# Two-layer trunk: convolution mixer, latent attention, gated FFNs, final norm

A Trainium2 kernel in Tile, and a series of changes to it. Each change is traced through the code, then its result is given.

Activations lie transposed in eight `h` tiles of 512 tokens, and `Weights` streams 128x128 weight blocks in chunks of eight, splitting each into an F32R high and low part on the scalar and vector engines. Each weight product takes three matmuls (high-high, high-low, low-high) accumulated in PSUM, and many column pairs use a seven-product block scheme (`P1` to `P7`) whose weight sums and, in the FFN layers, activation sums need spare tiles from pool `W.extra`. `Norm` gathers squares, forms a reciprocal root in `sums` and broadcasts it to a full tile in `spread`. FFN tails are queued in `pend` and interleaved with matmuls by `work`. All ordering comes from tile dependencies and slot counts: three `wraw`, `whi` and `wlo` slots, four banks for each of `p0` and `p1`, eight `hid` and eight `h` slots.

## The inputs

The reference program's inputs, by name, type and shape:

~~~text
x: float32 [1, 512, 1024]
a_mix_norm: float32 [1, 1024]
a_w_in: float32 [1, 1024, 3072]
a_conv: float32 [1, 3, 1024]
a_w_out: float32 [1, 1024, 1024]
b_mix_norm: float32 [1, 1024]
b_w_dq: float32 [1, 1024, 512]
b_q_norm: float32 [1, 512]
b_w_uq: float32 [1, 512, 1536]
b_w_o: float32 [1, 1024, 1024]
kv_in_norm: float32 [1024]
w_dkv: float32 [1024, 320]
kv_norm: float32 [256]
w_ukv: float32 [256, 2048]
ffn_norm: float32 [2, 1024]
ffn_w_up: float32 [2, 1024, 5632]
ffn_conv: float32 [2, 3, 5632]
ffn_w_down: float32 [2, 2816, 1024]
final_norm: float32 [1024]
~~~

## The kernel

This version passes the check below.

~~~python
from contextlib import ExitStack
import numpy as np
import concourse.bass as bass
import concourse.tile as tile
from concourse import mybir
from concourse.masks import make_identity
from concourse._compat import with_exitstack
F32 = mybir.dt.float32
F32R = mybir.dt.float32r
AF = mybir.ActivationFunctionType
ALU = mybir.AluOpType
AX = mybir.AxisListType
P = 128
T = 512
D = 1024
KD = D // P
Q = T // 2
DFF = 2816
NFF = DFF // P
PARTS = [(0, 4), (4, 8), (8, 12), (12, 16), (16, 22)]
HID = 8
FFN = [[("p", 0), ("p", 1), ("Q", 2)], [("p", 0), ("p", 1), ("p", 2), ("p", 3)]]
for _l in range(2):
    FFN[_l] += [("Q", 4 + 2 * _i, _i // 2, 4 * (_i % 2), 4 * (_i % 2) + 4) for _i in range(6)]
    FFN[_l] += [("Q", 16, 3, 0, 2), ("Q", 18, 3, 2, 4), ("Q", 20, 3, 4, 6), ("D", 3, 6, 8)]
FFN[0] += [("E", 4)]
FFN[1] += [("R", 0), ("R", 1), ("E", 4)]
NH = 8
EPS = 1e-6
SCALE = 192 ** -0.5
CB = 8
NEG = -3.0e38
G_MIX, G_FFN, G_KV, G_B, G_Q, G_C = 0, 8, 24, 32, 40, 44
C_A = 46
C_F = C_A + 24
NV = C_F + 2 * 3 * 2 * NFF
ORDER = [("v", 0), ("v", 1), ("r", 0), ("p", 0), ("p", 1)]
for _h in range(NH):
    ORDER += [("s", _h)] + ([("a", _h - 1)] if _h else [("r", 1), ("t", 0)])
    if _h < 6:
        ORDER += [("p", _h + 2)]
    elif _h == 6:
        ORDER += [("w", 1, 4, 8)]
    else:
        ORDER += [("w", 2, 4, 6)]
    ORDER += [("t", _h)] if _h else []
    ORDER += {3: [("w", 0, 0, 4)], 4: [("w", 0, 4, 8)], 5: [("w", 1, 0, 4)], 6: [("w", 2, 0, 4)],
              7: [("w", 2, 6, 8)]}.get(_h, [])
ORDER += [("a", 7), ("w", 3, 0, 8)]
def slots(layer):
    out = []
    for what, *a in FFN[layer]:
        if what == "Q":
            out += [(p, a[0]) for p in ("P1", "P2", "P6", "P5", "P7")]
            if len(a) > 1:
                out.append(("D", *a[1:]))
            out += [("P4", a[0]), ("P3", a[0])]
        else:
            out.append((what, *a))
    return out
MIX = {2: [0, "P1", "P2", "P6", "P5", "P7", 1, "P4", "P3"], 6: ["P1", "P2", "P6", "P5", "P7", 0, "P4", "P3", 1]}
MIX[4] = MIX[2]
PROD = {"P1": ("W11", "B", True, 0), "P2": ("W12", "A", True, 2), "P6": ("S2", "B", False, 6),
        "P5": ("S1", "C", True, 4), "P7": ("S3", "B", False, 5), "P4": ("W22", "B", False, 7),
        "P3": ("S4", "C", False, 3)}
class Plan:
    def __init__(self):
        self.kinds, self.loads, self.part = [], [], []
    def plain(self, blocks):
        for b in blocks:
            self.part.append(b)
            if len(self.part) == CB:
                self.kinds.append(("plain", []))
                self.loads.append(self.part)
                self.part = []
    def cols(self, name, m, ks):
        self.plain((name, k, m) for k in ks)
    def prod(self, p, name, *cols):
        assert not self.part
        kind = PROD[p][0]
        new = {"W11": ["11", "21", "22"], "W12": ["12"]}.get(kind, [])
        self.kinds.append((kind, new))
        for r in new:
            row, half = int(r[0]) - 1, int(r[1]) - 1
            self.loads.append([(name, 2 * i + half, cols[row] + s) for s in range(2) for i in range(KD // 2)])
def plan():
    p = Plan()
    for k in range(KD):
        for t in (1, 2, 0):
            p.cols("win", t * KD, [k])
    for t in (1, 2, 0):
        p.cols("win", t * KD + 1, range(KD))
    for m in range(2, KD, 2):
        for what in MIX[m]:
            if what in (0, 1):
                p.cols("win", m + what, range(KD))
            else:
                p.prod(what, "win", KD + m, 2 * KD + m)
    for m in range(KD):
        p.cols("wout", m, range(KD))
    def ffn(layer):
        for what, j, *h in slots(layer):
            if what == "p":
                p.cols(f"up{layer}", j, range(KD))
                p.cols(f"up{layer}", NFF + j, range(KD))
            elif what == "D" or what == "E" and layer == 0:
                for m in range(*(h or (0, KD))):
                    p.cols(f"dn{layer}", m, range(*PARTS[j]))
            elif what == "E":
                for half in range(2):
                    for k in range(*PARTS[j]):
                        p.plain(("dn1", k, 4 * half + c) for c in range(4))
            elif what != "R":
                p.prod(what, f"up{layer}", j, NFF + j)
    ffn(0)
    for k in range(KD):
        p.plain(("wd", k, m) for m in range(3))
    for m in range(4):
        p.cols("wq", m, range(KD))
    for what, n, *ms in ORDER:
        if what == "v":
            for k in range(2):
                p.plain(("wv", k, m) for m in range(4 * n, 4 * n + 4))
        elif what == "r":
            for m in range(2):
                p.cols("rope", 2 * n + m, range(4))
        elif what == "p":
            p.cols("wk", n, range(2))
            p.cols("qn", n, range(4))
        elif what == "w":
            for m in range(*ms):
                p.cols("wo", m, (2 * n, 2 * n + 1))
    ffn(1)
    assert not p.part
    return p
class Weights:
    def __init__(self, nc, pool, src):
        self.nc, self.pool, self.src = nc, pool, src
        self.kinds = plan().kinds
        self.n = len(self.kinds)
        self.raw, self.ready, self.done, self.pos = 0, [], 0, 0
        self.first, self.group, self.extra = [], {}, None
    def tile(self, tag, d, pool=None, bufs=3):
        return (pool or self.pool).tile([P, CB * P], d, tag=tag, name=f"{tag}{self.raw}_{len(self.ready)}", bufs=bufs)
    def load(self, t, a=0, z=CB, by=None):
        s = slice(a * P, z * P)
        (by or self.nc.sync).dma_start(t[:, s], self.src[self.raw][:, s])
        if z == CB:
            self.raw += 1
        return t
    def raw_tile(self):
        return self.tile("wraw", F32)
    def spare(self, role):
        return self.tile("x" + role, F32, self.extra, 1)
    def split(self, raw, a=0, z=CB):
        if a == 0:
            pool, n = (self.extra, 1) if self.extra and len(self.ready) % 4 == 3 else (self.pool, 3)
            self.ready.append(tuple(self.tile(t, F32R, pool, n) for t in ("whi", "wlo")))
        hi, lo = (t[:, a * P:z * P] for t in self.ready[-1])
        raw = raw[:, a * P:z * P]
        self.nc.scalar.activation(hi, raw, AF.Copy)
        self.nc.vector.tensor_tensor(lo, raw, hi, op=ALU.subtract)
    def prepare(self):
        c = len(self.ready)
        (kind, new), g = self.kinds[c], self.group
        for r in new:
            g[r] = self.load(self.raw_tile() if r == "11" else self.spare(r))
        if kind == "plain":
            raw = self.first.pop(0) if self.first else self.load(self.raw_tile())
        elif kind == "W11":
            g["s3"] = self.spare("s3")
            self.add(g["s3"], g["11"], g["21"])
            raw = g["11"]
        elif kind == "S2":
            g["s2"] = self.spare("s2")
            self.add(g["s2"], g["s3"], g["22"])
            raw = g["s2"]
        elif kind == "S1":
            raw = g["21"]
            self.add_to(raw, g["22"])
        elif kind == "S3":
            raw = g["s3"]
        elif kind == "S4":
            raw = g["s2"]
            self.add_to(raw, g["12"])
        else:
            raw = g[kind[1:]]
        self.split(raw)
    def add(self, o, a, b):
        self.nc.vector.tensor_tensor(o, a, b, op=ALU.add)
    def add_to(self, a, b):
        self.nc.gpsimd.dma_start(a, b, accum_op=ALU.add)
    def ahead(self):
        while len(self.ready) < min(self.n, self.done + (4 if self.extra else 3)):
            self.prepare()
    def take(self, n=1):
        o = self.pos
        assert o + n <= CB and self.kinds[self.done][0] == "plain"
        self.ahead()
        hi, lo = self.ready[self.done]
        self.pos += n
        if self.pos == CB:
            self.pos, self.done = 0, self.done + 1
        return hi[:, o * P:(o + n) * P], lo[:, o * P:(o + n) * P]
    def chunk(self, kind):
        assert self.pos == 0 and self.kinds[self.done][0] == kind
        self.ahead()
        self.done += 1
        return self.ready[self.done - 1]
@with_exitstack
def trunk(ctx: ExitStack, tc: tile.TileContext, xT, wst, pvec, tabs, sign, gfin, out):
    nc = tc.nc
    V, S, G, PE = nc.vector, nc.scalar, nc.gpsimd, nc.tensor
    def open_(name, side):
        p = tc.tile_pool(name=name, bufs=1, side=side, reuse_waits="tile")
        return p, p.__enter__()
    def close(p):
        p[0].__exit__(None, None, None)
    cp = ctx.enter_context(tc.tile_pool(name="cp", bufs=1, side="left"))
    wp = ctx.enter_context(tc.tile_pool(name="wp", bufs=1, side="left"))
    ap_ = ctx.enter_context(tc.tile_pool(name="ap", bufs=1, side="left"))
    pp = ctx.enter_context(tc.tile_pool(name="pp", bufs=4, space=bass.MemoryType.PSUM))
    def pad(pool, n):
        pool.tile([P, n // 4], F32, name=nm("pad"), bufs=1)
    uid = [0]
    def nm(s):
        uid[0] += 1
        return f"{s}_{uid[0]}"
    turn_ = [0]
    def bank(tag=None):
        if tag is None:
            turn_[0] ^= 1
            tag = f"p{turn_[0]}"
        return pp.tile([P, T], F32, tag=tag, name=nm("ps"), bufs=4)
    W = Weights(nc, wp, wst)
    pad(ctx.enter_context(tc.tile_pool(name="rp", bufs=1, side="right")), 32)
    pad(ap_, 32)
    sg = ap_.tile([P, 1], F32, name="sg")
    ss = [ap_.tile([P, 8], F32, name=f"ss{tb}") for tb in range(4)]
    pv = cp.tile([P, NV], F32, name="pv")
    S.dma_start(pv[:, :G_FFN], pvec[:, :G_FFN])
    ident = cp.tile([P, P], F32, name="ident")
    make_identity(nc, ident)
    ones_f = cp.tile([P, P], F32, name="ones_f")
    nc.gpsimd.memset(ones_f, 1.0)
    ones = cp.tile([P, P], F32R, name="ones")
    V.tensor_copy(ones, ones_f)
    S.activation(ones_f, ones_f, AF.Copy)
    def col(c):
        return pv[:, c:c + 1]
    def mm3(ps, w, a, start, stop):
        (wh, wl), (ah, al, *halves) = w, a
        if halves:
            for b in range(2):
                o, p, q = (t[:, b * Q:b * Q + Q] for t in (ps, ah, al))
                PE.matmul(o, wh, p, start=start and b == 0, stop=False, skip_group_check=True)
                PE.matmul(o, wh, q, start=False, stop=False, skip_group_check=True)
                PE.matmul(o, wl, p, start=False, stop=stop, skip_group_check=True)
            return
        PE.matmul(ps, wh, ah, start=start, stop=False)
        PE.matmul(ps, wh, al, start=False, stop=False)
        PE.matmul(ps, wl, ah, start=False, stop=stop)
    def gemm(slabs, mid=None, tag=None):
        ps = bank(tag)
        n = len(slabs)
        for i, a in enumerate(slabs):
            if mid and i == n // 2:
                mid()
            mm3(ps, W.take(), a, i == 0, i == n - 1)
        return ps
    def pair(pool, tag, bufs):
        return (pool.tile([P, T], F32R, tag=tag + "H", name=nm(tag + "H"), bufs=bufs),
                pool.tile([P, T], F32R, tag=tag + "L", name=nm(tag + "L"), bufs=bufs))
    def split(pool, tag, bufs, src, gain=None):
        hi, lo = pair(pool, tag, bufs)
        if gain is None:
            S.activation(hi, src, AF.Copy)
            V.tensor_tensor(lo, src, hi, op=ALU.subtract)
        else:
            S.activation(hi, src, AF.Copy, scale=gain)
            V.scalar_tensor_tensor(lo, src, gain, hi, op0=ALU.mult, op1=ALU.subtract)
        return hi, lo
    def spread2(ps, parts):
        for b in range(2):
            for i, d in enumerate(parts):
                o, d = (t[:, b * Q:b * Q + Q] for t in (ps, d))
                PE.matmul(o, ones, d, start=i == 0 and b == 0, stop=i == 1, skip_group_check=True)
    padded = []
    def hidden(pool, n, src):
        o = split(pool, "hid", n, src)
        if pool not in padded:
            padded.append(pool)
            pad(pool, 320)
        return *o, True
    class Norm:
        def __init__(self):
            self.acc = ap_.tile([P, T], F32, tag="acc", name=nm("acc"), bufs=1)
            self.n = 0
        def add(self, src):
            if self.n == 0:
                S.activation(self.acc, src, AF.Square)
            else:
                sq = ap_.tile([P, T], F32, tag="sq", name=nm("sq"), bufs=2)
                S.activation(sq, src, AF.Square)
                V.tensor_tensor(self.acc, self.acc, sq, op=ALU.add)
            self.n += 1
        def sums(self, tag=None):
            hi, lo = (ap_.tile([P, T], F32R, tag="sq", name=nm("na"), bufs=2) for _ in range(2))
            S.activation(hi, self.acc, AF.Copy)
            V.tensor_tensor(lo, self.acc, hi, op=ALU.subtract)
            ps = bank(tag)
            spread2(ps, (hi, lo))
            c = ap_.tile([P, 16], F32, tag="nc", name=nm("nc"), bufs=2)
            d = ap_.tile([P, T], F32, tag="sq", name=nm("nd"), bufs=2)
            for b in range(4):
                bs = slice(b * P, b * P + P)
                V.tensor_tensor_reduce(out=d[:, bs], in0=ps[:, bs], in1=ident, scale=1.0, scalar=0.0,
                                       op0=ALU.mult, op1=ALU.add, accum_out=c[:, b:b + 1])
            v, t, r, e = (c[:, 4 * i:4 * i + 4] for i in range(4))
            V.tensor_scalar(v, v, 1.0 / (self.n * P), EPS, op0=ALU.mult, op1=ALU.add)
            S.activation(t, v, AF.Sqrt)
            V.reciprocal(r, t)
            V.tensor_tensor(t, v, r, op=ALU.mult)
            V.tensor_tensor(t, t, r, op=ALU.mult)
            V.tensor_scalar(t, t, -0.5, 1.5, op0=ALU.mult, op1=ALU.add)
            V.tensor_tensor(r, r, t, op=ALU.mult)
            rh = ap_.tile([P, 4], F32R, tag="nh", name=nm("nh"), bufs=2)
            S.activation(rh, r, AF.Copy)
            V.tensor_tensor(e, r, rh, op=ALU.subtract)
            self.d, self.r = [], ap_.tile([P, T], F32, tag="rstd", name=nm("rstd"), bufs=2)
            for x in (rh.bitcast(F32), e):
                d = ap_.tile([P, T], F32R, tag="sq", name=nm("nd"), bufs=2)
                for b in range(4):
                    V.tensor_scalar(d[:, b * P:b * P + P], ident, x[:, b:b + 1], None, op0=ALU.mult)
                self.d.append(d)
        def spread(self, tag=None):
            ps = bank(tag)
            spread2(ps, self.d)
            S.activation(self.r, ps, AF.Copy)
    def conv(pool, tag, src, c, step, bufs=2):
        o = pool.tile([P, T], F32, tag=tag, name=nm(tag), bufs=bufs)
        S.activation(o, src, AF.Copy, scale=col(c + 2 * step))
        V.scalar_tensor_tensor(o[:, 1:], src[:, :T - 1], col(c + step), o[:, 1:], op0=ALU.mult, op1=ALU.add)
        V.scalar_tensor_tensor(o[:, 2:], src[:, :T - 2], col(c), o[:, 2:], op0=ALU.mult, op1=ALU.add)
        return o
    def scaled(pool, tag, ps, r, bufs=2):
        o = pool.tile([P, T], F32, tag=tag, name=nm(tag), bufs=bufs)
        V.tensor_tensor(o, ps, r, op=ALU.mult)
        return o
    def start_x(xp):
        pad(xp, 192)
        x = [tuple(xp.tile([P, 8 * 256], F32R, tag="x" + t, name=nm("x" + t), bufs=KD // 2) for t in "HL")
             for _ in range(KD // 2)]
        pad(xp, 320)
        return x
    def slab(x, k, c):
        hi, lo = (t[:, (k % 2) * T:(k % 2) * T + T] for t in x[k // 2])
        S.activation(hi, h[k], AF.Copy, scale=col(c + k))
        V.scalar_tensor_tensor(lo, h[k], col(c + k), hi, op0=ALU.mult, op1=ALU.subtract)
        return hi, lo, True
    def product(p, x, a):
        kind, b, begins, xb = PROD[p]
        if b not in a:
            a[b] = bank("p0")
        ps, (wh, wl) = a[b], W.chunk(kind)
        for i in range(KD // 2):
            ah, al = (t[:, xb * Q:xb * Q + Q] for t in x[i])
            for s in range(2):
                w = slice((s * KD // 2 + i) * P, (s * KD // 2 + i) * P + P)
                o, z = ps[:, s * Q:s * Q + Q], i == KD // 2 - 1
                PE.matmul(o, wh[:, w], ah, start=begins and i == 0 and s == 0, stop=False, skip_group_check=True)
                PE.matmul(o, wl[:, w], ah, start=False, stop=False, skip_group_check=True)
                PE.matmul(o, wh[:, w], al, start=False, stop=z, skip_group_check=True)
    class Out:
        def __init__(self, pool, tag, bufs, fa, fb):
            self.ps, self.t, self.pool, self.tag, self.bufs, self.f = {}, [None, None], pool, tag, bufs, (fa, fb)
        def part(self, n, half):
            return self.t[n][:, :, half * Q:half * Q + Q]
        def keep(self, n, half):
            if self.t[n] is None:
                self.t[n] = self.pool.tile([P, 2, T], F32, tag=self.tag, name=nm(self.tag), bufs=self.bufs)
            S.activation(self.part(n, half), self.bank("B"), AF.Copy)
        def bank(self, b):
            return self.ps[b].rearrange("p (s t) -> p s t", s=2)
        def out(self, n, half, b=None):
            o, f = self.part(n, half), self.f[n]
            if f is not None:
                f = bass.AP(f.tensor, f.offset + half * Q, [f.ap[0], [0, 2], [1, Q]])
            if b:
                V.tensor_tensor(o, self.bank(b), o, op=ALU.add)
            src = o if b else self.bank("B")
            if n:
                V.scalar_tensor_tensor(o, src, -1.0, f, op0=ALU.mult, op1=ALU.mult)
            elif f is not None:
                V.tensor_tensor(o, src, f, op=ALU.mult)
    def xsums(x, i, c0, room=None):
        q = Q
        v, w = (room() if room else W.spare(t) for t in (("s3", "s2"), ("12", "22"))[i % 2])
        for k in (2 * i, 2 * i + 1):
            S.activation(v[:, (k % 2) * T:(k % 2) * T + T], h[k], AF.Copy, scale=col(c0 + k))
        x11, x12, x21, x22 = (v[:, b * q:b * q + q] for b in range(4))
        t1, t3, n2, t4 = (w[:, b * q:b * q + q] for b in range(4))
        V.tensor_tensor(t1, x11, x12, op=ALU.subtract)
        V.tensor_tensor(t3, x22, x12, op=ALU.subtract)
        V.scalar_tensor_tensor(n2, t1, -1.0, x22, op0=ALU.mult, op1=ALU.subtract)
        V.scalar_tensor_tensor(t4, n2, -1.0, x21, op0=ALU.mult, op1=ALU.subtract)
        hi, lo = (t[:, 4 * q:] for t in x[i])
        S.activation(hi, w, AF.Copy)
        V.tensor_tensor(lo, w, hi, op=ALU.subtract)
    fin, r = [], {}
    def residual(half):
        tp = [bank() for _ in range(4)]
        for tb in range(4):
            for k in range(4):
                PE.transpose(tp[tb][:, k * P:k * P + P], h[4 * half + k][:, tb * P:tb * P + P], ident)
        for tb in range(4):
            r[tb, half] = ap_.tile([P, T], F32, tag="h", name=nm("r"), bufs=KD)
            S.activation(r[tb, half], tp[tb], AF.Copy)
    def ffn(fp, layer, x, rstd, last, late=()):
        q = Q
        hid, pend, acc, first = {}, [], {}, []
        hg = [(*(t[:, (k % 2) * T:(k % 2) * T + T] for t in x[k // 2]), True) for k in range(KD)]
        def work(n):
            for _ in range(min(n, len(pend))):
                pend.pop(0)()
        def tail(j, g, u):
            def conv1(src, n):
                c = C_F + layer * 6 * NFF + n * NFF + j
                o = bank("p1")
                S.activation(o, src, AF.Copy, scale=col(c + 4 * NFF))
                V.scalar_tensor_tensor(o[:, 1:], src[:, :T - 1], col(c + 2 * NFF), o[:, 1:], op0=ALU.mult, op1=ALU.add)
                V.scalar_tensor_tensor(o[:, 2:], src[:, :T - 2], col(c), o[:, 2:], op0=ALU.mult, op1=ALU.add)
                return o
            def one():
                sg = fp.tile([P, T], F32, tag="sg", name=nm("sg"), bufs=1)
                S.activation(sg, conv1(g, 0), AF.Silu)
                cell.append(sg)
            def two():
                o = conv1(u, 1)
                V.tensor_tensor(o, o, cell[0], op=ALU.mult)
                hid[j] = hidden(fp, HID, o)
            cell = []
            pend.extend([one, two])
        def pair(j, pss):
            xs = fp.tile([P, 2, T], F32, tag="xs", name=nm("xs"), bufs=3)
            for n in range(2):
                V.tensor_tensor(xs[:, n], pss[n], rstd[0], op=ALU.mult)
            tail(j, xs[:, 0], xs[:, 1])
        def after(p, j):
            a = acc[j]
            if p == "P1":
                a.keep(0, 0)
            elif p == "P6":
                a.keep(0, 1)
            elif p == "P7":
                if ("Q", j) in FFN[layer]:
                    a.keep(1, 1)
                    work(len(pend))
                else:
                    work(len(pend))
                    a.keep(1, 1)
                a.out(0, 0, "A")
                a.out(1, 1, "C")
            elif p == "P4":
                a.out(1, 0)
            elif p == "P3":
                a.out(0, 1, "C")
                for s in range(2):
                    tail(j + s, a.t[0][:, s], a.t[1][:, s])
        def step(part, m):
            ps = gemm([hid[j] for j in range(*PARTS[part])], None, "p1")
            V.tensor_tensor(h[m], ps, h[m], op=ALU.add)
        for what, j, *hs in slots(layer):
            if what == "p":
                none = rstd[0] is None
                tag = "p0" if none and not first else "p1"
                pss = [gemm(hg, (lambda: norm.sums("p0")) if none and first else None, tag)]
                work(1)
                pss.append(gemm(hg, None, tag))
                if none and not first:
                    first.append((j, pss))
                    continue
                if none:
                    norm.spread("p0")
                    rstd[0] = norm.r
                    pair(*first[0])
                    pair(j, pss)
                    for f in late:
                        f()
                    continue
                work(1 if j < 4 else len(pend))
                pair(j, pss)
                work(1)
            elif what == "D":
                for m in range(*hs):
                    step(j, m)
                    work(1)
            elif what == "E":
                last(j, hid, work)
            elif what == "R":
                work(len(pend))
                residual(j)
            else:
                if what == "P1":
                    acc[j] = Out(fp, "xs", 3, rstd[0], rstd[0])
                product(what, x, acc[j].ps)
                if what == "P7" and j == NFF - 2:
                    W.extra = None
                after(what, j)
                work(1)
        work(len(pend))
    h, hg = [], []
    norm = Norm()
    xp = open_("x0", "left")
    W.extra, x = xp[1], start_x(xp[1])
    def load_x(n):
        for _ in range(n):
            t = ap_.tile([P, T], F32, tag="h", name=nm("h"), bufs=KD)
            nc.sync.dma_start(t, xT[len(h)])
            h.append(t)
    def split_x(n):
        for _ in range(n):
            hg.append(slab(x, len(hg), G_MIX))
    warm = bank()
    wide = bass.AP(ones.tensor, ones.offset, [ones.ap[0], [0, 4], [1, P]])
    for i in range(9):
        PE.matmul(warm.rearrange("p (a b) -> p a b", a=4), ones, wide, start=True, stop=True)
    w0 = [W.raw_tile() for _ in range(3)]
    W.load(w0[0], 0, 3, S)
    W.load(w0[0], 3, 8, S)
    load_x(3)
    W.load(w0[1])
    load_x(2)
    W.load(w0[2])
    load_x(3)
    nc.sync.dma_start(pv[:, G_FFN:], pvec[:, G_FFN:])
    split_x(1)
    W.split(w0[0], 0, 3)
    split_x(1)
    W.split(w0[0], 3, 8)
    split_x(1)
    W.split(w0[1])
    split_x(2)
    W.split(w0[2])
    split_x(3)
    fpp, fm = open_("f0", "right"), open_("fm", "right")
    fp = fm[1]
    rstd = None
    ys = []
    ys = [None] * KD
    def room():
        return fp.tile([P, 2 * T], F32, tag="gx", name=nm("gx"), bufs=3)
    def factor(m, cn):
        o = fp.tile([P, T], F32, tag="gc", name=nm("gc"), bufs=2)
        c = C_A + m
        S.activation(o, cn, AF.Copy, scale=col(c + 2 * KD))
        V.scalar_tensor_tensor(o[:, 1:], cn[:, :T - 1], col(c + KD), o[:, 1:], op0=ALU.mult, op1=ALU.add)
        V.scalar_tensor_tensor(o[:, 2:], cn[:, :T - 2], col(c), o[:, 2:], op0=ALU.mult, op1=ALU.add)
        return o
    def gate(m, ps, cc):
        V.tensor_tensor(ps, ps, rstd, op=ALU.mult)
        V.tensor_tensor(ps, ps, cc, op=ALU.mult)
        ys[m] = hidden(fpp[1], KD, ps)
    def mix(m, pc, ph, pb):
        t = room()
        cn, hn = t[:, :T], t[:, T:]
        V.tensor_tensor(hn, ph, r2, op=ALU.mult)
        V.tensor_tensor(cn, pc, hn, op=ALU.mult)
        gate(m, pb, factor(m, cn))
    pss = [[bank() for _ in range(3)]]
    for k in range(KD):
        for ps in pss[0]:
            mm3(ps, W.take(), hg[k], k == 0, k == KD - 1)
    for k in range(KD):
        norm.add(h[k])
    pad(ap_, 128)
    pss.append([gemm(hg, norm.sums)])
    for i in range(2):
        xsums(x, i, G_MIX, room)
    pss[1].append(gemm(hg))
    pss[1].append(gemm(hg, norm.spread))
    rstd = norm.r
    r2 = ap_.tile([P, T], F32, tag="rstd", name=nm("r2"), bufs=2)
    S.activation(r2, rstd, AF.Square)
    mix(0, *pss[0])
    for i in range(2, 4):
        xsums(x, i, G_MIX, room)
    mix(1, *pss[1])
    for m in range(2, KD, 2):
        a = Out(fp, "gx", 3, None, r2)
        b, cc = {}, []
        for p in MIX[m]:
            if p in (0, 1):
                b[p] = gemm(hg, None, "p1")
                continue
            product(p, x, a.ps)
            if p == "P1":
                a.keep(0, 0)
            elif p == "P6":
                a.keep(0, 1)
            elif p == "P7":
                a.keep(1, 1)
                a.out(0, 0, "A")
                a.out(1, 1, "C")
            elif p == "P4":
                a.out(1, 0)
            elif p == "P3":
                a.out(0, 1, "C")
                for s in range(2):
                    cn = a.t[0][:, s]
                    V.tensor_tensor(cn, cn, a.t[1][:, s], op=ALU.mult)
                    cc.append(factor(m + s, cn))
                    if s in b:
                        gate(m + s, b.pop(s), cc[s])
        if b:
            gate(m + 1, b[1], cc[1])
    close(fm)
    norm, x = Norm(), [tuple(xp[1].tile([P, 8 * 256], F32R, tag="x" + t, name=nm("x" + t), bufs=KD // 2) for t in "HL")
                       for _ in range(KD // 2)]
    for m in range(KD):
        ps = gemm(ys)
        V.tensor_tensor(h[m], ps, h[m], op=ALU.add)
        slab(x, m, G_FFN)
        norm.add(h[m])
        if m % 2:
            xsums(x, m // 2, G_FFN)
    close(fpp)
    fpp = open_("f1", "right")
    hp, hg = [], []
    def last0(part, hid, work):
        nonlocal norm
        work(1)
        close(xp)
        hp.append(open_("hg1", "left"))
        norm = Norm()
        for m in range(KD):
            if m == 1:
                work(4)
            ps = gemm([hid[j] for j in range(*PARTS[part])], None, "p0")
            V.tensor_tensor(h[m], ps, h[m], op=ALU.add)
            hg.append(split(hp[0][1], "hg", KD, h[m], col(G_KV + m)))
            norm.add(h[m])
    ffn(fpp[1], 0, x, [None], last0)
    close(fpp)
    hp = hp[0]
    ao = open_("ao", "right")
    aa = open_("at", "right")
    at = aa[1]
    if True:
        mask = at.tile([P, T], F32, name="mask")
        ct = at.tile([P, 2, T], F32, name="ct")
        nc.sync.dma_start(mask, tabs[2])
        nc.sync.dma_start(ct, tabs[0:2].rearrange("n p t -> p n t"))
        nc.sync.dma_start(sg, sign)
        cos, sin = (ct[:, i, :] for i in range(2))
        pd = [bank() for _ in range(3)]
        hb = []
        for k in range(KD):
            for ps in pd:
                mm3(ps, W.take(), hg[k], k == 0, k == KD - 1)
            hb.append(split(hp[1], "hg", KD, h[k], col(G_B + k)))
            if k == 3:
                norm.sums()
            if k == 6:
                norm.spread()
                rstd = norm.r
        hg = hb
        cn, norm = [], Norm()
        for i in range(2):
            cn.append(scaled(at, "tm", pd[i], rstd, 5))
            norm.add(cn[i])
        kr = scaled(at, "tm", pd[2], rstd, 5)
        ks = at.tile([P, T], F32, tag="tm", name="ks", bufs=5)
        for i in range(4):
            nc.sync.dma_start(ks[32 * i:32 * i + 32, :], kr[32 * (i ^ 1):32 * (i ^ 1) + 32, :])
        def query(ps):
            t = scaled(at, "tm", ps, rstd, 5)
            normq.add(t)
            ql.append(split(at, "ql", 4, t, col(G_Q + len(ql))))
        ql, ckv = [], []
        pq = [gemm(hg)]
        pq.append(gemm(hg, norm.sums))
        normq = Norm()
        query(pq[0])
        pq.append(gemm(hg))
        query(pq[1])
        pq.append(gemm(hg, norm.spread))
        for i in range(2):
            V.tensor_tensor(cn[i], cn[i], norm.r, op=ALU.mult)
            ckv.append(split(at, "ckv", 2, cn[i], col(G_C + i)))
        query(pq[2])
        query(pq[3])
        vs, kro = {}, []
        def values(half):
            wv = [W.take(4) for _ in range(2)]
            for tb in range(4):
                ps = bank()
                for k in range(2):
                    (wh, wl), (ch, cl) = wv[k], ckv[k]
                    ts_ = slice(tb * P, tb * P + P)
                    PE.matmul(ps, ch[:, ts_], wh, start=k == 0, stop=False)
                    PE.matmul(ps, ch[:, ts_], wl, start=False, stop=False)
                    PE.matmul(ps, cl[:, ts_], wh, start=False, stop=k == 1)
                vs[tb, half] = split(hp[1], "hg", KD, ps)
                if half == 1 and tb == 0:
                    normq.sums()
            if half == 0:
                G.tensor_tensor(kr, kr, cos, op=ALU.mult)
                G.tensor_tensor(ks, ks, sin, op=ALU.mult)
                V.scalar_tensor_tensor(kr, ks, sg, kr, op0=ALU.mult, op1=ALU.add)
                kro.extend(split(at, "kr", 1, kr))
        qr = []
        def rope(half):
            pa, pb = gemm(ql), gemm(ql, None if half else normq.spread)
            a, b = (scaled(at, "tm", ps, normq.r, 5) for ps in (pa, pb))
            t, u = (at.tile([P, T], F32, tag="tm", name=nm("rp"), bufs=5) for _ in range(2))
            V.tensor_tensor(u, b, sin, op=ALU.mult)
            V.tensor_tensor(t, a, cos, op=ALU.mult)
            V.tensor_tensor(a, a, sin, op=ALU.mult)
            V.tensor_tensor(b, b, cos, op=ALU.mult)
            V.tensor_tensor(t, t, u, op=ALU.subtract)
            V.tensor_tensor(a, a, b, op=ALU.add)
            s1, s2 = split(ao[1], "o", 4, t), split(ao[1], "o", 4, a)
            for i in range(4):
                q = at.tile([P, T], F32R, tag="qr", name=nm("qr"), bufs=NH)
                for r, s in enumerate((s1[0], s2[0], s1[1], s2[1])):
                    nc.sync.dma_start(q[32 * r:32 * r + 32, :].bitcast(F32), s[32 * i:32 * i + 32, :].bitcast(F32))
                qr.append(q)
        qk, es, pts, os_, sums = {}, {}, {}, {}, {}
        def project(hd):
            pk, pq = gemm(ckv), gemm(ql)
            kn = split(at, "kn", 2, pk)
            qf = scaled(at, "tm", pq, normq.r, 5)
            qk[hd] = kn, split(at, "qs", 2, qf)
        def scores(hd):
            kn, qn = qk.pop(hd)
            for i in range(4):
                n = (i + 1) * P
                qs = slice(i * P, i * P + P)
                sp = bank()
                PE.matmul(sp[:, :n], qn[0][:, qs], kn[0][:, :n], start=True, stop=False)
                PE.matmul(sp[:, :n], qn[0][:, qs], kn[1][:, :n], start=False, stop=False)
                PE.matmul(sp[:, :n], qn[1][:, qs], kn[0][:, :n], start=False, stop=False)
                PE.matmul(sp[:, :n], qr[hd][:, qs], kro[0][:, :n], start=False, stop=False)
                PE.matmul(sp[:, :n], qr[hd][:, qs], kro[1][:, :n], start=False, stop=True)
                e = at.tile([P, n], F32, tag=f"e{i}", name=nm("e"), bufs=1)
                st = at.tile([P, 32], F32, tag="st", name=nm("st"), bufs=4)
                V.tensor_tensor_reduce(out=e, in0=sp[:, :n], in1=mask[:, T - n:], scale=1.0, scalar=NEG,
                                       op0=ALU.add, op1=ALU.max, accum_out=st[:, 0:1])
                V.tensor_scalar(st[:, 1:2], st[:, 0:1], -SCALE, None, op0=ALU.mult)
                S.activation(e, e, AF.Exp, bias=st[:, 1:2], scale=SCALE, accum_out=st[:, 2:3])
                V.reciprocal(st[:, 3:4], st[:, 2:3])
                V.tensor_scalar(e, e, st[:, 3:4], None, op0=ALU.mult)
                es[i] = e
        def turn(hd):
            pts[hd] = pt = [at.tile([P, 1664], F32R, tag=f"pt{i}", name=nm("pt"), bufs=1) for i in range(2)]
            for i in range(4):
                n = (i + 1) * P
                tp = bank()
                for j in range(i + 1):
                    PE.transpose(tp[:, j * P:j * P + P], es[i][:, j * P:j * P + P], ident)
                src = tp[:, :n].rearrange("p (j c) -> p j c", c=P)
                dst = [bass.AP(x.tensor, x.offset + i * P, [x.ap[0], [384, i + 1], [1, P]]) for x in pt]
                S.activation(dst[0], src, AF.Copy)
                V.tensor_tensor(dst[1], src, dst[0], op=ALU.subtract)
        def attend(hd):
            ps, pt = bank(), pts.pop(hd)
            for j in range(4):
                vh, vl = (x[:, (hd % 4) * P:(hd % 4) * P + P] for x in vs[j, hd // 4])
                ph, pl = (x[:, 512 * j:384 * j + 512] for x in pt)
                o = ps[:, j * P:]
                PE.matmul(o, vh, ph, start=j == 0, stop=False)
                PE.matmul(o, vh, pl, start=False, stop=False)
                PE.matmul(o, vl, ph, start=False, stop=j == 3)
            os_[hd] = split(ao[1], "o", 4, ps)
        norm = Norm()
        def output(g, m0, m1):
            nonlocal aa, xp, x
            if g == 3:
                close(aa)
                close(hp)
                xp = open_("x1", "left")
                W.extra, x = xp[1], start_x(xp[1])
            for m in range(m0, m1):
                ps = gemm([os_[2 * g], os_[2 * g + 1]])
                V.tensor_tensor(h[m], ps, h[m], op=ALU.add)
                if g == 3:
                    slab(x, m, G_FFN + KD)
                    norm.add(h[m])
        for what, *a in ORDER:
            {"v": values, "r": rope, "p": project, "s": scores, "t": turn, "a": attend, "w": output}[what](*a)
    close(ao)
    fpp = open_("f2", "right")
    fp = fpp[1]
    if True:
        def store(tb):
            for i in range(2):
                x, c, gf = r[tb, i], ss[tb][:, 7:8], fin[0]
                if i == 0 or tb == 2:
                    S.activation(x, x, AF.Copy, scale=c)
                else:
                    V.scalar_tensor_tensor(x, x, c, gf[:, T:], op0=ALU.mult, op1=ALU.mult)
                nc.sync.dma_start(out[tb * P:tb * P + P, i * T:i * T + T], x)
        def last1(part, hid, work):
            work(99)
            close(xp)
            fin.extend([open_("fin", "left")])
            fin.insert(0, fin[0][1].tile([P, D], F32, name="gf"))
            nc.sync.dma_start(fin[0], gfin.partition_broadcast(P))
            for half in range(2):
                down1(part, half, hid)
        def down1(part, half, hid):
            ks = list(range(*PARTS[part]))
            n, gf, last = len(ks), fin[0], half == 1
            ws = [None] * n
            cuts = [[(0, T)]] * 4
            if last:
                cuts = cuts[:3] + [[(0, T // 2), (T // 2, T)]]
            ps = [[bank() for _ in c] for c in cuts]
            def step(tb, k, i):
                a, z = cuts[tb][i]
                (wh, wl), (ah, al) = (x[:, a:z] for x in ws[k]), (x[:, tb * P:tb * P + P] for x in hid[ks[k]][:2])
                o = ps[tb][i][:, :z - a]
                PE.matmul(o, ah, wh, start=k == 0, stop=False)
                PE.matmul(o, ah, wl, start=False, stop=False)
                PE.matmul(o, al, wh, start=False, stop=k == n - 1)
            nk = 0 if last else n
            for k in range(nk):
                ws[k] = W.take(4)
                for tb in range(4):
                    for i in range(len(cuts[tb])):
                        step(tb, k, i)
            for k in range(nk, n):
                ws[k] = W.take(4)
            for tb in range(4):
                x, c = r[tb, half], [ss[tb][:, i:i + 1] for i in range(8)]
                for i, (a, z) in enumerate(cuts[tb]):
                    for k in range(nk, n):
                        step(tb, k, i)
                    V.tensor_tensor(x[:, a:z], ps[tb][i][:, :z - a], x[:, a:z], op=ALU.add)
                    if True:
                        sq = ap_.tile([P, T], F32, tag="sq", name=nm("sq"), bufs=2)
                        if len(cuts[tb]) == 1:
                            S.activation(sq[:, a:z], x[:, a:z], AF.Square, accum_out=c[half + i])
                        else:
                            V.tensor_tensor_reduce(out=sq[:, a:z], in0=x[:, a:z], in1=x[:, a:z], scale=1.0,
                                                   scalar=0.0, op0=ALU.mult, op1=ALU.add, accum_out=c[half + i])
                if half == 0:
                    V.tensor_tensor(x, x, gf[:, :T], op=ALU.mult)
                    V.tensor_scalar(c[3], c[0], 1.0 / D, EPS, op0=ALU.mult, op1=ALU.add)
                if last:
                    for i in range(len(cuts[tb])):
                        V.scalar_tensor_tensor(c[3], c[1 + i], 1.0 / D, c[3], op0=ALU.mult, op1=ALU.add)
                    S.activation(c[4], c[3], AF.Sqrt)
                    V.reciprocal(c[5], c[4])
                    V.scalar_tensor_tensor(c[6], c[5], c[5], c[3], op0=ALU.mult, op1=ALU.mult)
                    V.tensor_scalar(c[6], c[6], -0.5, 1.5, op0=ALU.mult, op1=ALU.add)
                    V.tensor_tensor(c[7], c[5], c[6], op=ALU.mult)
                    if tb == 2:
                        G.tensor_tensor(x, x, gf[:, T:], op=ALU.mult)
                    store(tb)
        ffn(fp, 1, x, [None], last1, [lambda i=i: xsums(x, i, G_FFN + KD) for i in range(KD // 2)])
    close(fpp)
    close(fin[1])
    assert W.done == W.n
def _blocks(w):
    k, m = w.shape
    return w.reshape(k // P, P, m // P, P).transpose(0, 2, 1, 3)
def _stream(i):
    wd = i["w_dkv"]
    ukv = i["w_ukv"].reshape(256, NH, 2, P)
    uq = i["b_w_uq"][0].reshape(512, NH, 192)
    rope = uq[:, :, 128:].reshape(512, 2, 4, 2, 32).transpose(0, 1, 3, 2, 4).reshape(512, 512)
    b = {
        "win": i["a_w_in"][0], "wout": i["a_w_out"][0],
        "up0": i["ffn_w_up"][0], "up1": i["ffn_w_up"][1], "dn0": i["ffn_w_down"][0], "dn1": i["ffn_w_down"][1],
        "wd": np.concatenate([wd[:, :256], wd[:, 256:], wd[:, 256:]], axis=1), "wq": i["b_w_dq"][0],
        "wk": ukv[:, :, 0].reshape(256, D), "wv": ukv[:, :, 1].reshape(256, D),
        "rope": rope, "qn": uq[:, :, :128].reshape(512, D), "wo": i["b_w_o"][0],
    }
    b = {k: _blocks(w) for k, w in b.items()}
    loads = plan().loads
    a = np.empty((len(loads), P, CB, P), np.float32)
    for c, blocks in enumerate(loads):
        for o, (name, k, m) in enumerate(blocks):
            a[c, :, o] = b[name][k, m]
    return a.reshape(len(loads), P, CB * P)
def _vectors(i):
    def c(v):
        return np.asarray(v).reshape(-1, P).T
    parts = [c(i["a_mix_norm"][0]), c(i["ffn_norm"][0]), c(i["ffn_norm"][1]), c(i["kv_in_norm"]),
             c(i["b_mix_norm"][0]), c(i["b_q_norm"][0]), c(i["kv_norm"]), c(i["a_conv"][0]),
             c(i["ffn_conv"][0]), c(i["ffn_conv"][1])]
    return np.ascontiguousarray(np.concatenate(parts, axis=1))
def _tables():
    f = np.float32
    inv = f(1.0) / (f(10000.0) ** (np.arange(0, 64, 2, dtype=f) / f(64)))
    ang = np.arange(T, dtype=f)[None, :] * inv[:, None]
    c, s = np.cos(ang), np.sin(ang)
    mask = np.zeros((P, T), f)
    mask[:, T - P:] = np.where(np.arange(P)[None, :] <= np.arange(P)[:, None], 0.0, NEG)
    return np.stack([np.tile(c, (4, 1)), np.tile(s, (4, 1)), mask]).astype(f)
def kernel(**inputs):
    import concourse.bacc as bacc
    from concourse.bass_utils import run_bass_kernel_spmd
    i = {k: np.asarray(v) for k, v in inputs.items()}
    arrays = {
        "xT": np.ascontiguousarray(i["x"][0].T).reshape(KD, P, T),
        "wst": _stream(i),
        "pvec": _vectors(i),
        "tabs": _tables(),
        "sign": np.repeat(np.array([-1, 1, -1, 1], np.float32), 32).reshape(P, 1),
        "gfin": np.ascontiguousarray(i["final_norm"]),
    }
    nc = bacc.Bacc("TRN2", target_bir_lowering=False, num_devices=1)
    args = [nc.dram_tensor(k, a.shape, F32, kind="ExternalInput").ap() for k, a in arrays.items()]
    args.append(nc.dram_tensor("out", (T, D), F32, kind="ExternalOutput").ap())
    with tile.TileContext(nc) as tc:
        trunk(tc, *args)
    r = run_bass_kernel_spmd(nc, [arrays], core_ids=[0])
    return r.results[0]["out"].reshape(1, T, D)
~~~

## The check

Each version is built for the chip and then run in the instruction-level simulator with its race detector on. The run must end, and the outputs must be finite and agree with the reference within bounds. A version can fail by a data race (a PSUM bank conflict among them), a semaphore race, a deadlock, NaN or inf, wrong values, a read of memory that it has not written, or a refusal by the build. The simulator fills memory that was never written with NaN and refuses most reads of bytes that still belong to an earlier tile. Tile gives a tile its slot at its first write; tiles of one tag take their slots in the order in which the code first writes them, while other ready work may be reordered; a deadlock over slots is found when the kernel is built.

## Change 1, to the kernel above

~~~diff
--- before.py
+++ after.py
@@ -22,7 +22,7 @@
 FFN = [[("p", 0), ("p", 1), ("Q", 2)], [("p", 0), ("p", 1), ("p", 2), ("p", 3)]]
 for _l in range(2):
     FFN[_l] += [("Q", 4 + 2 * _i, _i // 2, 4 * (_i % 2), 4 * (_i % 2) + 4) for _i in range(6)]
-    FFN[_l] += [("Q", 16, 3, 0, 2), ("Q", 18, 3, 2, 4), ("Q", 20, 3, 4, 6), ("D", 3, 6, 8)]
+    FFN[_l] += [("Q", 16, 3, 0, 2), ("Q", 18, 3, 2, 4), ("p", 20), ("p", 21), ("D", 3, 4, 8)]
 FFN[0] += [("E", 4)]
 FFN[1] += [("R", 0), ("R", 1), ("E", 4)]
 NH = 8
@@ -142,9 +142,9 @@
         self.first, self.group, self.extra = [], {}, None
     def tile(self, tag, d, pool=None, bufs=3):
         return (pool or self.pool).tile([P, CB * P], d, tag=tag, name=f"{tag}{self.raw}_{len(self.ready)}", bufs=bufs)
-    def load(self, t, a=0, z=CB, by=None):
+    def load(self, t, a=0, z=CB):
         s = slice(a * P, z * P)
-        (by or self.nc.sync).dma_start(t[:, s], self.src[self.raw][:, s])
+        self.nc.sync.dma_start(t[:, s], self.src[self.raw][:, s])
         if z == CB:
             self.raw += 1
         return t
@@ -238,7 +238,7 @@
     sg = ap_.tile([P, 1], F32, name="sg")
     ss = [ap_.tile([P, 8], F32, name=f"ss{tb}") for tb in range(4)]
     pv = cp.tile([P, NV], F32, name="pv")
-    S.dma_start(pv[:, :G_FFN], pvec[:, :G_FFN])
+    G.dma_start(pv[:, :G_FFN], pvec[:, :G_FFN])
     ident = cp.tile([P, P], F32, name="ident")
     make_identity(nc, ident)
     ones_f = cp.tile([P, P], F32, name="ones_f")
@@ -473,6 +473,8 @@
         for what, j, *hs in slots(layer):
             if what == "p":
                 none = rstd[0] is None
+                if j == NFF - 1:
+                    W.extra = None
                 tag = "p0" if none and not first else "p1"
                 pss = [gemm(hg, (lambda: norm.sums("p0")) if none and first else None, tag)]
                 work(1)
@@ -522,13 +524,14 @@
         for _ in range(n):
             hg.append(slab(x, len(hg), G_MIX))
     warm = bank()
-    wide = bass.AP(ones.tensor, ones.offset, [ones.ap[0], [0, 4], [1, P]])
-    for i in range(9):
-        PE.matmul(warm.rearrange("p (a b) -> p a b", a=4), ones, wide, start=True, stop=True)
+    for i in range(24):
+        PE.matmul(warm[:, :P], ones, ones, start=True, stop=True)
     w0 = [W.raw_tile() for _ in range(3)]
-    W.load(w0[0], 0, 3, S)
-    W.load(w0[0], 3, 8, S)
-    load_x(3)
+    load_x(1)
+    W.load(w0[0], 0, 3)
+    load_x(1)
+    W.load(w0[0], 3, 8)
+    load_x(1)
     W.load(w0[1])
     load_x(2)
     W.load(w0[2])
~~~

The change computes hidden blocks 20 and 21 of both layers as plain columns instead of a `Q` product, regroups the `D` steps of part 3, clears `W.extra` at block 21, and reorders the opening loads and warm-up. Two things are to be checked: whether `hid[20]` and `hid[21]` get slots while `D` steps still read `hid[12]` and `hid[13]`, and whether every chunk held in `W.extra` is consumed before `close(xp)`.

`hidden(fp, HID, o)` gives tags `hidH` and `hidL` eight slots each. When block 20 comes, blocks 12 to 19 hold them, and `step(3, 7)` is the last reader of block 12. `two` of block 20 is traced inside block 21, and `two` of block 21 after `step(3, 4)`, so both writes wait for the four `D` steps. Meanwhile each keeps its `o` in a `p1` bank, two of four. The steps need `hid[12]` to `hid[15]`, `h[m]`, two weight chunks and a `p1` bank, none of which waits on block 20 or 21. They run through the other two banks, and the slots pass on.

With `W.extra` set, `ahead` keeps four chunks. Its last such call is in block 20's second column, so that chunk, both columns of block 21 and the first `D` chunk are prepared. One of four consecutive indices meets `len(self.ready) % 4 == 3`. `step(3, 5)` consumes the last of the four. No product follows block 18, so `spare` is not called again, and `close(xp)` comes in the later `E` slot.

Verdict: it passes the check.

Result: the version passed the check.

## Change 2, to the kernel above

~~~diff
--- before.py
+++ after.py
@@ -573,12 +573,12 @@
             mm3(ps, W.take(), hg[k], k == 0, k == KD - 1)
     for k in range(KD):
         norm.add(h[k])
-    pad(ap_, 128)
-    pss.append([gemm(hg, norm.sums)])
+    pad(ap_, 320)
+    pss.append([gemm(hg)])
     for i in range(2):
         xsums(x, i, G_MIX, room)
+    pss[1].append(gemm(hg, norm.sums))
     pss[1].append(gemm(hg))
-    pss[1].append(gemm(hg, norm.spread))
     rstd = norm.r
     r2 = ap_.tile([P, T], F32, tag="rstd", name=nm("r2"), bufs=2)
     S.activation(r2, rstd, AF.Square)
~~~

The change enlarges a pad in `ap_` from 128 to 320 bytes, moves `norm.sums` to the second of block 1's three `gemm` calls, and passes no `mid` to the other two. Two things are to be checked: whether the larger pad leaves room for every later tile and pool, and whether `norm.r` is written before `r2` and `gate` read it as `rstd`.

`ap_` stays open to the end. Padded to 32 bytes, its tiles are the first pad, `sg` and `ss` 192, `acc` 2,048, `sq` 4,096, `nc` 128, `nh` 64, `rstd` 4,096, `h` 16,384 and now 320: 27,328 bytes per partition. While `at` is open there are also `cp` 2,880, `wp` 36,864, `hg1` 32,768, `rp` 32 and `ao` 16,384. `at` itself needs 96,768: `mask` and `ct` 6,144, `tm` 10,240, `ql` 16,384, `ckv` 8,192, `kr` 4,096, `qr` 16,384, `kn` and `qs` 16,384, `e` 5,120, `st` 512, `pt` 13,312. The sum is 213,024. The Trainium skill's page "SBUF — State Buffer" leaves about 208 KiB, about 212,800 bytes, so `at` has no room.

`self.r` is made in `sums` and written only in `spread`. The three `gemm` calls now pass only `norm.sums`, so `r2` and `gate` read a tile without a writer, a second fault. Pool room is refused while `trunk` is being traced. A missing first write shows only when the traced work is scheduled afterwards, so `at` is met first.

Verdict: the build refuses it.

Result: the version was refused by the build.

~~~text
ValueError: Not enough space for pool "at" with 94.5 kb per partition, max_allocated=0 in MemoryType.SB. There was 94.3125 kb per partition left
  Pool allocated at kernel.py:216
  line 919, in kernel: trunk(tc, *args)
~~~

## Change 3, on top of change 1

This one passes the check and is taken as given; a later change starts from it.

~~~diff
--- before.py
+++ after.py
@@ -506,8 +506,6 @@
                 if what == "P1":
                     acc[j] = Out(fp, "xs", 3, rstd[0], rstd[0])
                 product(what, x, acc[j].ps)
-                if what == "P7" and j == NFF - 2:
-                    W.extra = None
                 after(what, j)
                 work(1)
         work(len(pend))
~~~

## Change 4, to the kernel above

~~~diff
--- before.py
+++ after.py
@@ -19,7 +19,7 @@
 NFF = DFF // P
 PARTS = [(0, 4), (4, 8), (8, 12), (12, 16), (16, 22)]
 HID = 8
-FFN = [[("p", 0), ("p", 1), ("Q", 2)], [("p", 0), ("p", 1), ("p", 2), ("p", 3)]]
+FFN = [[("p", 0), ("p", 1), ("Q", 2)] for _ in range(2)]
 for _l in range(2):
     FFN[_l] += [("Q", 4 + 2 * _i, _i // 2, 4 * (_i % 2), 4 * (_i % 2) + 4) for _i in range(6)]
     FFN[_l] += [("Q", 16, 3, 0, 2), ("Q", 18, 3, 2, 4), ("Q", 20, 3, 4, 6), ("D", 3, 6, 8)]
~~~

The change gives layer 1 the same opening as layer 0, so blocks 2 and 3 are computed by a `Q` product right after plain blocks 0 and 1. Two things are to be checked: whether the `late` calls of `xsums` can get their `W.spare` slots given the chunks `W.ahead` has already prepared, and whether `x[i][:, 4 * q:]` is written before `product` reads it for `P6`.

`late` runs after block 1. Its second column's `take` calls `ahead`, which has by then prepared `P1`, `P2` and `P6`. So `g["s3"]`, `g["12"]` and `g["s2"]` are first written before any `xsums`, and each spare tag has one slot. `xsums(x, 0, ...)` wants `W.spare("s3")` and `W.spare("s2")`. The `s2` slot is free only after the last read of `g["s2"]`, which is the `split` that prepares `P3` (`S4`).

`P6`, `P5`, `P7` and `P4` read blocks 6, 4, 5 and 7 of every `x[i]`. Only `xsums` writes these, through `t[:, 4 * q:]`. The four chunks therefore keep their `whi` and `wlo` slots until `xsums` of index 0 is done. There are three slots in `wp` and one in `W.extra`. `P3` lies four chunks after `P6`, so it falls in the same pool, whose slots are all held.

The circle closes: `xsums` waits for the slot of `g["s2"]`, that for the `split` of `P3`, that for a `whi` slot, and that for products which wait for `xsums`.

Verdict: it deadlocks.

Result: the version deadlocked.

~~~text
DeadlockException: Deadlock detected!
Tile wraw137_182_9314 (needed by I-9315, InstDMACopy from kernel.py::147) is waiting for a slot of tag 'wraw' of pool 'wp' (bufs=3); all of that tag's slots are held by wraw131_173_8964, wraw135_178_9151, wraw136_179_9192.
Tile x21138_182_9316 (needed by I-9317, InstDMACopy from kernel.py::147) is waiting for a slot of tag 'x21' of pool 'x1' (bufs=1); all of that tag's slots are held by x21132_173_8966.
Tile whi131_172_8927 (needed by I-8929, InstActivation from kernel.py::161) is waiting for a slot of tag 'whi' of pool 'wp' (bufs=3); all of that tag's slots are held by whi131_168_8709, whi131_169_8815, whi131_170_8852.
Tile xs3131_169_8793 (needed by I-8795, InstActivation from kernel.py::400) is waiting for a slot of tag 'xs3' of pool 'x1' (bufs=1); all of that tag's slots are held by xs3131_169_8773.
[cut]
~~~

## Change 5, to the kernel above

~~~diff
--- before.py
+++ after.py
@@ -750,7 +750,7 @@
                 V.tensor_scalar(st[:, 1:2], st[:, 0:1], -SCALE, None, op0=ALU.mult)
                 S.activation(e, e, AF.Exp, bias=st[:, 1:2], scale=SCALE, accum_out=st[:, 2:3])
                 V.reciprocal(st[:, 3:4], st[:, 2:3])
-                V.tensor_scalar(e, e, st[:, 3:4], None, op0=ALU.mult)
+                S.activation(e, e, AF.Copy, scale=st[:, 3:4])
                 es[i] = e
         def turn(hd):
             pts[hd] = pt = [at.tile([P, 1664], F32R, tag=f"pt{i}", name=nm("pt"), bufs=1) for i in range(2)]
@@ -809,6 +809,8 @@
             nc.sync.dma_start(fin[0], gfin.partition_broadcast(P))
             for half in range(2):
                 down1(part, half, hid)
+                if half == 0:
+                    residual(1)
         def down1(part, half, hid):
             ks = list(range(*PARTS[part]))
             n, gf, last = len(ks), fin[0], half == 1
~~~

The change scales `e` by the reciprocal sum on the scalar engine instead of the vector engine, and calls `residual(1)` between the two halves of `down1` while `("R", 1)` stays in `FFN[1]`. Two things are to be checked: whether `e` is scaled by a finished `st[:, 3:4]` before `turn` transposes it, and whether both sets of `r[tb, 1]` get `h` slots with `h[4]` to `h[7]` read twice.

`V.reciprocal(st[:, 3:4], st[:, 2:3])` writes the scale, `S.activation(e, e, AF.Copy, scale=st[:, 3:4])` reads it and rewrites `e`, and `turn` transposes `es[i]`. Each step reads the tile the one before wrote, so the tracked dependencies order all three. The Trainium skill's page "ScalarE: Activation LUTs" gives scale times input in one rounding, with scale a per-partition operand, so `e` is the same product.

`("R", 1)` transposes `h[4]` to `h[7]` into two `p0` and two `p1` banks. Its four copies must wait, because those `h` tiles now have later readers. `down1` half 0 takes the remaining two of each tag and reads `r[tb, 0]`, `gf`, `hid` and weights, none of which waits on those copies, so it finishes and frees them. The added `residual(1)` transposes in these banks, the last read of `h[4]` to `h[7]`. Their four slots go to the first set, which nobody reads, and then to the second. `down1` never writes `h`, so both sets hold equal values, and half 1 reads the newer entries of `r`.

Verdict: it passes the check.

Result: the version passed the check.

## Change 6, on top of change 3

~~~diff
--- before.py
+++ after.py
@@ -751,7 +751,7 @@
                 V.tensor_scalar(st[:, 1:2], st[:, 0:1], -SCALE, None, op0=ALU.mult)
                 S.activation(e, e, AF.Exp, bias=st[:, 1:2], scale=SCALE, accum_out=st[:, 2:3])
                 V.reciprocal(st[:, 3:4], st[:, 2:3])
-                V.tensor_scalar(e, e, st[:, 3:4], None, op0=ALU.mult)
+                S.activation(e, e, AF.Copy, scale=st[:, 3:4])
                 es[i] = e
         def turn(hd):
             pts[hd] = pt = [at.tile([P, 1664], F32R, tag=f"pt{i}", name=nm("pt"), bufs=1) for i in range(2)]
@@ -810,6 +810,8 @@
             nc.sync.dma_start(fin[0], gfin.partition_broadcast(P))
             for half in range(2):
                 down1(part, half, hid)
+                if half == 0:
+                    residual(1)
         def down1(part, half, hid):
             ks = list(range(*PARTS[part]))
             n, gf, last = len(ks), fin[0], half == 1
~~~

The change moves the softmax scaling of `e` to a scalar-engine `Copy` and adds a `residual(1)` call after the first half of `down1`, with `("R", 1)` still listed in `FFN[1]`. Two things are to be checked: whether the second `residual(1)` reads intact `h[4]` to `h[7]` and finds PSUM and `h` slots, and whether the in-place `Copy` with `scale=st[:, 3:4]` yields the same `e`.

`("D", 3, 4, 8)` makes the last writes of `h[4]` to `h[7]`, ahead of `("R", 0)`. `down1` adds into `r[tb, half]`, never into `h`, so the added call reads the same data. Banks per tag are four. The call from `("R", 1)` keeps two of each, since its copies need `h` slots that the later reads still hold. `down1` half 0 uses the other two, reads `r[tb, 0]`, `gf`, `hid[16]` to `hid[21]` and weights, none of which waits on those copies, and frees them. The added transposes run there and end the life of `h[4]` to `h[7]`. Four slots pass to the first set of `r[tb, 1]`, which has no reader, and from it to the second, which half 1 uses. `residual` takes no weight chunk, so the stream stays in step.

`Exp` fills `e` and `st[:, 2:3]` on the scalar engine, the vector engine writes `st[:, 3:4]`, and the in-place `Copy` waits on both. It multiplies each row by its own reciprocal, as `V.tensor_scalar` did, and `turn` waits for that write.

Verdict: it passes the check.

Result: the version passed the check.
